# A change to a kernel

A Trainium2 kernel in raw Bass. Each change is traced through the code before it is run; then its result is given, and at the end why.

## The inputs

From the reference program:

~~~python
D_MODEL = 1024
BATCH = 1
SEQ = 1024
DEPTH = 1
PLE_DIM = 256
EPS = 1e-6
HG_HEADS = 4
HG_DK = 128
HG_DV = 128
HG_WIDTH = HG_HEADS * HG_DK
HG_CHUNK = 64
RET_HEADS = 4
RET_DK = 128
RET_DV = 256
RET_QK_WIDTH = RET_HEADS * RET_DK
RET_V_WIDTH = RET_HEADS * RET_DV
RET_CHUNK = 128
ROPE_BASE = 10000.0
IN_SPLITS = [HG_WIDTH, HG_WIDTH, HG_WIDTH, HG_WIDTH,
             RET_QK_WIDTH, RET_QK_WIDTH, RET_V_WIDTH, RET_V_WIDTH,
             D_MODEL, D_MODEL]
IN_TOTAL = sum(IN_SPLITS)
N_GROUPS = 4
EXPERTS_PER_GROUP = 8
N_EXPERTS = N_GROUPS * EXPERTS_PER_GROUP
TOP_K_IN_GROUP = 2
D_EXPERT = 256
kernel_name = 'hybrid_hgrn2_retention_hmoe_block'
_drawn_inputs = setup_inputs
def setup_inputs(seed: int = 0) -> dict:
    key = jax.random.key(seed)
    ks = jax.random.split(key, 24)
    f32 = jnp.float32
    def nrm(k, shape, fan):
        return jax.random.normal(k, shape, f32) * (fan ** -0.5)
    def gain(k, shape):
        return 1.0 + 0.02 * jax.random.normal(k, shape, f32)
    return {
        'x': jax.random.normal(ks[0], (BATCH, SEQ, D_MODEL), f32),
        'p': jax.random.normal(ks[1], (DEPTH, BATCH, SEQ, PLE_DIM), f32),
        'mix_norm': gain(ks[2], (DEPTH, D_MODEL)),
        'w_in': nrm(ks[3], (DEPTH, D_MODEL, IN_TOTAL), D_MODEL),
        'hg_lb_logits': 0.5 * jax.random.normal(ks[4], (DEPTH + 1, HG_WIDTH), f32),
        'hg_norm': gain(ks[5], (DEPTH, HG_DV)),
        'ret_norm': gain(ks[6], (DEPTH, RET_DV)),
        'w_branch_a': nrm(ks[7], (DEPTH, HG_WIDTH, D_MODEL), HG_WIDTH),
        'w_branch_b': nrm(ks[8], (DEPTH, RET_V_WIDTH, D_MODEL), RET_V_WIDTH),
        'w_out': nrm(ks[9], (DEPTH, D_MODEL, D_MODEL), D_MODEL),
        'ffn_norm': gain(ks[10], (DEPTH, D_MODEL)),
        'w_router_group': nrm(ks[11], (DEPTH, D_MODEL, N_GROUPS), D_MODEL),
        'b_router_group': 0.01 * jax.random.normal(ks[12], (DEPTH, N_GROUPS), f32),
        'w_router_expert': nrm(ks[13], (DEPTH, D_MODEL, N_EXPERTS), D_MODEL),
        'b_router_expert': 0.01 * jax.random.normal(ks[14], (DEPTH, N_EXPERTS), f32),
        'w_expert_gate': nrm(ks[15], (DEPTH, N_EXPERTS, D_MODEL, D_EXPERT), D_MODEL),
        'w_expert_up': nrm(ks[16], (DEPTH, N_EXPERTS, D_MODEL, D_EXPERT), D_MODEL),
        'w_expert_down': nrm(ks[17], (DEPTH, N_EXPERTS, D_EXPERT, D_MODEL), D_EXPERT),
        'ple_norm': gain(ks[18], (DEPTH, D_MODEL)),
        'w_ple_gate': nrm(ks[19], (DEPTH, D_MODEL, D_MODEL), D_MODEL),
        'w_ple_proj': nrm(ks[20], (DEPTH, PLE_DIM, D_MODEL), PLE_DIM),
        'final_norm': gain(ks[21], (D_MODEL,)),
    }
def setup_inputs(seed=0):
    import zlib
    import numpy as np
    out = dict(_drawn_inputs(seed))
    spreads = {}
    factors = {'hg_norm': 10.97,
     'ret_norm': 11.892,
     'b_router_group': 6.343,
     'b_router_expert': 14.468,
     'ple_norm': 64.0,
     'final_norm': 7.563,
     'ffn_norm': 3.167}
    for name, (base, spread) in spreads.items():
        noise = np.random.default_rng([zlib.crc32(name.encode()), seed]).standard_normal(out[name].shape)
        drawn = base * np.exp(spread * noise) if base else spread * noise
        out[name] = __import__('jax').numpy.asarray(drawn.astype(out[name].dtype))
    for name, factor in factors.items():
        out[name] = (out[name] * factor).astype(out[name].dtype)
    return out
~~~

## The kernel

This version passes the check below. Parts that the changes do not touch are left out, as marked.

~~~python
from contextlib import ExitStack
import numpy as np
import concourse.bass as bass
import concourse.mybir as mybir
F32 = mybir.dt.float32
F32R = mybir.dt.float32r
I32 = mybir.dt.int32
ALU = mybir.AluOpType
ACT = mybir.ActivationFunctionType
AX = mybir.AxisListType
P = 128
S = 1024
# ... lines 13 to 126 left out
    def load(self, sp, i, u, src, kt=KT):
# ... lines 128 to 141 left out
def normalised_values(nc, dram, kept):
    W, BLOCKS, QUARTERS = 512, (HI, RV, RV + 512), 4
    KQ = KT // QUARTERS
    with Memory(nc, "vals") as m:
# ... lines 146 to 157 left out
        consts = m.sem("consts")
        summed, mean_ok, rooted, rstd_ok = m.sem("summed"), m.sem("mean_ok"), m.sem("rooted"), m.sem("rstd_ok")
        scaled, turned_ok, hT_hi_ok, hT_lo_ok = m.sem("scaled"), m.sem("turned_ok"), m.sem("hT_hi_ok"), m.sem("hT_lo_ok")
        w_hi_ok, w_lo_ok, full = m.sem("w_hi_ok"), m.sem("w_lo_ok"), m.sem("full")
# ... lines 162 to 173 left out
        def _(sp):
            def load_x(t):
                sp.dma_start(x(t), dram["x"][t * P:(t + 1) * P, :]).then_inc(x_in[t], 16)
            def load_w(b, n):
                if b:
                    sp.wait_ge(w_hi_ok, 4 * (b - 1) + n + 1)
                src = dram["w_in"].rearrange("(k p) c -> p k c", p=P)[:, quarter(n), BLOCKS[b]:BLOCKS[b] + W]
                sp.dma_start(w_raw[:, b % 2, quarter(n), :], src).then_inc(w_in[n], 16)
            load_x(0)
            sp.dma_start(gain_row[:], dram["mix_norm_row"].to_broadcast([P, D])).then_inc(consts, 16)
            sp.dma_start(ident[:], dram["ident"]).then_inc(consts, 16)
            load_w(0, 0)
            load_x(1)
            for n in range(1, QUARTERS):
                load_w(0, n)
            for t in range(2, TT):
                load_x(t)
            for n in range(QUARTERS):
                load_w(1, n)
# ... lines 193 to 196 left out
            for n in range(QUARTERS):
                load_w(2, n)
# ... lines 199 to 251 left out
        def _(dve):
            def weights(b, n):
                dve.wait_ge(w_hi_ok, 4 * b + n + 1)
                raw = w_raw[:, b % 2, quarter(n), :]
                nc.vector.tensor_tensor(w_lo[:, b % 2, quarter(n), :], raw, w_hi[:, b % 2, quarter(n), :].bitcast(F32),
                                        ALU.subtract).then_inc(w_lo_ok, 1)
# ... lines 258 to 278 left out
            dve.wait_ge(consts, 32)
# ... lines 280 to 304 left out
        def _(pe):
# ... lines 306 to 313 left out
            def products(b, t, halfway=None):
                g = group(b, t)
                store_before(pe, g)
                for k in range(KT):
# ... lines 318 to 321 left out
                    if k % KQ == 0 and t == 0:
                        pe.wait_ge(w_lo_ok, 4 * b + k // KQ + 1)
# ... lines 324 to 329 left out
            pe.wait_ge(consts, 32)
# ... lines 331 to 351 left out
def hgrn_heads(nc, dram, kept):
# ... lines 353 to 355 left out
    with Memory(nc, "hgrn") as m:
# ... lines 357 to 371 left out
        consts, bound_d, bound, zeroed = m.sem("consts"), m.sem("bound_d"), m.sem("bound"), m.sem("zeroed")
# ... lines 373 to 402 left out
        def _(sp):
            sp.dma_start(masks[:], dram["hg_masks"]).then_inc(consts, 16)
            sp.dma_start(logits[:], dram["hg_lb_logits"]).then_inc(consts, 16)
# ... lines 406 to 468 left out
        def _(dve):
# ... lines 470 to 472 left out
            dve.wait_ge(consts, 32)
# ... lines 474 to 646 left out
                keys(i, 0)
                keys(i, 1)
                next_piece(early + 6)
                updates(i, 0)
                updates(i, 1)
                next_piece(early + 7)
                output(i, 0)
                output(i, 1)
def exchange_halves(sp, raw, swapped, copied, swap_ok, i):
    H = P // 2
    sp.wait_ge(copied, 2 * i + 2)
    sp.dma_start(swapped[0:H], raw[H:P]).then_inc(swap_ok, 16)
    sp.dma_start(swapped[H:P], raw[0:H]).then_inc(swap_ok, 16)
def retention_heads(nc, dram, kept):
    NC = TT
    with Memory(nc, "reten") as m:
        SUMS = TT // RET_HEADS
        sq = m.sb("sq", [P, 2, HALF])
        mean, root, rstd = m.sb("mean", [P, TT, HEADS - 1]), m.sb("root", [P, TT, HEADS - 1]), kept["rstd"]
        raw, swapped, copied, swap_ok = kept["raw"], kept["swapped"], kept["copied"], kept["swap_ok"]
        rot = m.sb("rot", [P, 2, S])
        q_in = m.sb("q_in", [P, S])
        k_tok = m.sb("k_tok", [P, NC, P])
        scores = m.sb("scores", [P, NC, P])
        state = m.sb("state", [P, NC, RET_DV])
        cos, sin = m.sb("cos", [P, S]), m.sb("sin", [P, S])
        intra = m.sb("intra", [P, RET_HEADS, P])
        inter = m.sb("inter", [P, RET_HEADS, P])
        to_state = m.sb("to_state", [P, RET_HEADS])
        decay = m.sb("decay", [P, RET_HEADS])
        sums = kept["sums"]
        keys_ps = m.ps("keys", [P, 4, P])
        pairs = m.ps("pairs", [P, 4, P])
        kv = m.ps("kv", [P, 2, RET_DV])
        outs = m.ps("outs", [P, 2, RET_DV])
        consts, zeroed = m.sem("consts"), m.sem("zeroed")
        T_bufs = [Board(nc, kept["start"]).pair(f"T_buf{n}", 197 + 2 * n, [P, HALF]) for n in range(4)]
        T_sum, T_hi_ok, T_lo_ok, T_out = m.sem("T_sum"), m.sem("T_hi_ok"), m.sem("T_lo_ok"), [m.sem(f"T_out{n}") for n in range(4)]
        projected = m.sem("projected")
        parts, rot_ok, q_in_ok = m.sem("parts"), m.sem("rot_ok"), m.sem("q_in_ok")
        k_turned, k_tok_ok = m.sem("k_turned"), m.sem("k_tok_ok")
        paired, scored = m.sem("paired"), m.sem("scored")
        kv_ok, state_ok = m.sem("kv_ok"), m.sem("state_ok")
        out_ok, out_stored = m.sem("out_ok"), m.sem("out_stored")
        squared, reduced = m.sem("squared"), m.sem("reduced")
        means, rooted, rstd_ok = m.sem("means"), m.sem("rooted"), kept["rstd_ok"]
        ring = Ring(nc, m, KT, P, projected, slots=kept["weight_slots"], asked=kept["asked"]["reten"],
                    split=kept["reten_split"])
        values, ident = kept["values"], kept["ident"]
        w_in = dram["w_in"].rearrange("(k p) c -> p k c", p=P)
        SU = NC - 1
        block = m.block()
        def outs_of(g):
            return keys_ps[:].rearrange("p a b -> p (a b)").rearrange("p (u v) -> p u v", u=2) if g % 2 else outs[:]
        def parts_of(i):
            parts = [(values[:, t, 0:HG_W], mean[:, t, 0:HG_HEADS], HG_DV) for t in range(SUMS * i, SUMS * i + SUMS)]
            if i:
                col = HG_W + (i - 1) * RET_DV
                parts += [(values[:, 2 * g:2 * g + 2, col:col + RET_DV], mean[:, 2 * g:2 * g + 2, HG_HEADS + i - 1], RET_DV)
                          for g in range(4)]
            return parts
        def T_high(act, i, n):
            at, buf, out = {1: (3, 2, 48 * i), 2: (5, 2, 48 * i + 16), 4: (7, 2, 48 * i + 32), 3: (10, 1, 32 * i + 16)}[n]
            act.wait_ge(T_sum, 10 * i + at)
            if out:
                act.wait_ge(T_out[buf], out)
            if n != 3 and (n != 1 or i):
                act.wait_ge(T_lo_ok, 4 * i + T_ORDER.index(n))
            nc.scalar.copy(T_bufs[buf][1][:], T_bufs[T_AT[n]][0][:]).then_inc(T_hi_ok, 1)
        def T_store(sp, i, n):
            nth, hi_at, lo_at = T_ORDER.index(n), (1 if n == 3 else 2), T_AT[n]
            for part, buf, ready in ((0, hi_at, T_hi_ok), (1, lo_at, T_lo_ok)):
                sp.wait_ge(ready, 4 * i + nth + 1)
                sp.dma_start(dram["quarter_sums"][n - 1, part, :, i, :], T_bufs[buf][1][:].bitcast(F32)).then_inc(T_out[buf], 16)
        T_ORDER = (1, 2, 4, 3)
        T_AT = {1: 0, 2: 1, 4: 3, 3: 0}
        def parts_before(i):
            return sum(len(parts_of(n)) for n in range(i))
        @block.sync
        def _(sp):
# ... lines 727 to 732 stand in the diff
                    exchange_halves(sp, raw, swapped, copied, swap_ok, i)
                if i + 2 == RET_HEADS:
                    ring.load(sp, i + 1, 0, w_in[:, :, HGATE:HGATE + P])
                    ring.load(sp, i + 1, 1, w_in[:, :, HGATE + P:HGATE + 2 * P])
                if i + 2 < RET_HEADS:
                    ring.load(sp, i + 1, 0, w_in[:, :, RQ + (i + 2) * RET_DK:RQ + (i + 3) * RET_DK])
# ... lines 739 to 745 stand in the diff
            for buf, stores in enumerate((2, 2, 3, 1)):
                sp.wait_ge(T_out[buf], 16 * stores * RET_HEADS)
        @block.scalar
        def _(act):
            def copies(i, u):
                act.wait_ge(rot_ok, 2 * i)
# ... lines 752 to 763 stand in the diff
                    if n == parts_before(i) + SUMS:
                        act.wait_ge(out_stored, 4 * i)
                    to = sq[:, n % 2, :]
                    nc.scalar.activation(to if len(src.shape) == 2 else to.rearrange("p (t c) -> p t c", t=2), src,
                                         ACT.Square).then_inc(squared, 1)
                keys(0)
# ... lines 770 to 777 stand in the diff
                        if i + 2 <= RET_HEADS:
                            ring.split_hi(act, i + 1, u)
                    else:
                        act.wait_ge(kept["asked"]["gate"][u], 16)
# ... lines 782 to 788 stand in the diff
                    nc.scalar.activation(root[:], mean[:], ACT.Sqrt).then_inc(rooted, 1)
                for g in range(4):
                    act.wait_ge(out_ok, 4 * i + g + 1)
                    nc.scalar.copy(values[:, 2 * g:2 * g + 2, HG_W + i * RET_DV:HG_W + (i + 1) * RET_DV],
                                   outs_of(g)).then_inc(out_stored, 1)
            for i in range(RET_HEADS):
                head(i)
        @block.vector
# ... lines 797 to 803 stand in the diff
                nc.vector.tensor_tensor(rot[:], raw[:], bc(cos[:], 1, 2), ALU.mult).then_inc(parts, 1)
            def by_sin(i):
                dve.wait_ge(swap_ok, 32 * i + 32)
                nc.vector.tensor_tensor(swapped[:], swapped[:], bc(sin[:], 1, 2), ALU.mult).then_inc(parts, 1)
# ... lines 808 to 815 stand in the diff
                    nc.vector.tensor_tensor(scores[:, 4 * half:4 * half + 4, :], pairs[:],
                                            intra[:, i:i + 1, :].to_broadcast([P, 4, P]), ALU.mult).then_inc(scored, 1)
                def states(g):
                    dve.wait_ge(kv_ok, 4 * i + g + 1)
                    for c in range(2 * g, min(2 * g + 2, SU)):
                        if c:
                            dve.wait_ge(state_ok, SU * i + c)
                        nc.vector.scalar_tensor_tensor(out=state[:, c + 1, :], in0=state[:, c, :],
                                                       scalar=decay[:, i:i + 1], in1=kv[:, c % 2, :],
                                                       op0=ALU.mult, op1=ALU.add).then_inc(state_ok, 1)
                def T_make(n, out, *terms):
                    out = T_bufs[out][0][:]
                    (a, b, op), rest = terms[0], terms[1:]
                    to.link(nc.vector.tensor_tensor(out, a, b, op))
                    for b, op in rest:
                        to.link(nc.vector.tensor_tensor(out, out, b, op))
                    assert to.n == 10 * i + n
                def T_low(n):
                    dve.wait_ge(T_hi_ok, 4 * i + T_ORDER.index(n) + 1)
                    buf = T_AT[n]
                    nc.vector.tensor_tensor(T_bufs[buf][1][:], T_bufs[buf][0][:],
                                            T_bufs[1 if n == 3 else 2][1][:].bitcast(F32), ALU.subtract).then_inc(T_lo_ok, 1)
                def T_begin():
                    if i:
                        dve.wait_ge(T_out[0], 32 * i)
                    T_make(3, 0, (B12[0], B11[0], ALU.subtract), (B12[1], ALU.add), (B11[1], ALU.subtract))
                    if i:
                        dve.wait_ge(T_out[1], 32 * i)
                    T_make(5, 1, (B22[0], T_bufs[0][0][:], ALU.subtract), (B22[1], ALU.add))
                def T_middle():
                    T_low(1)
                    if i:
# ... lines 848 to 854 stand in the diff
                    T_low(4)
                    T_low(3)
                B11, B12, B21, B22 = ([kept[name][:, 4 * k + i, r * HALF:(r + 1) * HALF].bitcast(F32)
                                       for name in ("hT_hi", "hT_lo")] for k in range(2) for r in range(2))
                def reduce():
                    for n, (_, sums_at, width) in enumerate(parts_of(i), parts_before(i)):
# ... lines 861 to 866 stand in the diff
                nc.vector.tensor_tensor(q_in[:].rearrange("p (n c) -> p n c", c=P),
                                        rot[:, 0, :].rearrange("p (n c) -> p n c", c=P),
                                        inter[:, i:i + 1, :].to_broadcast([P, NC, P]), ALU.mult).then_inc(q_in_ok, 1)
                reduce()
                score(0)
# ... lines 872 to 889 stand in the diff
                    by_cos(i + 1)
                states(2)
                if i + 1 < RET_HEADS:
                    ring.split_lo(dve, i + 1, 1)
                states(3)
                if i + 1 < RET_HEADS:
                    by_sin(i + 1)
                else:
                    for u in range(2):
                        dve.wait_ge(kept["gate_split"][0], u + 1)
                        nc.vector.tensor_tensor(ring.lo[:, u], ring.raw[:, u], ring.hi[:, u].bitcast(F32),
                                                ALU.subtract).then_inc(kept["gate_split"][1], 1)
                    dve.wait_ge(rooted, 1)
                    nc.vector.reciprocal(rstd[:, :, 0:HEADS - 1], root[:]).then_inc(rstd_ok, 1)
            for i in range(RET_HEADS):
                head(i)
        @block.tensor
        def _(pe):
            def project(i, u, halves=(0, 1)):
                if 0 in halves:
                    pe.wait_ge(copied, 2 if i == 1 else 2 * i - 1 + u)
                project_block(nc, pe, ring, kept, i - 1, u, sums[:, u], projected, halves)
            def chunk(t, c):
                return t[:, c * P:(c + 1) * P]
            def v_of(i, c):
                return values[:, c, HG_W + i * RET_DV:HG_W + (i + 1) * RET_DV]
            def head(i):
                def keys(half):
                    pe.wait_ge(rot_ok, 2 * i + 2)
                    if half:
                        pe.wait_ge(k_tok_ok, 2 * i + half)
                    elif i:
                        pe.wait_ge(out_stored, 4 * i)
                    for j in range(4):
                        mm = nc.tensor.transpose(keys_ps[:, j, :], chunk(rot[:, 1, :], 4 * half + j), ident[:])
                    mm.then_inc(k_turned, 1)
                def pair(half):
                    if half or i:
                        pe.wait_ge(scored, 2 * i + half)
                    for j in range(4):
                        c = 4 * half + j
                        mm = nc.tensor.matmul(pairs[:, j, :], chunk(rot[:, 1, :], c), chunk(rot[:, 0, :], c),
                                              start=True, stop=True)
                    mm.then_inc(paired, 1)
                def updates(g):
                    if g:
                        pe.wait_ge(state_ok, SU * i + 2 * g)
                    else:
                        pe.wait_ge(k_tok_ok, 2 * i + 2)
                        if i:
                            pe.wait_ge(state_ok, SU * i)
                    for c in range(2 * g, min(2 * g + 2, SU)):
                        mm = nc.tensor.matmul(kv[:, c % 2, :], k_tok[:, c, :], v_of(i, c), start=True, stop=True)
                    mm.then_inc(kv_ok, 1)
                def output(g):
                    if g >= 2 or (i and g == 0):
                        pe.wait_ge(out_stored, 4 * i + g - 1)
                    pe.wait_ge(scored, 2 * i + g // 2 + 1)
                    pe.wait_ge(q_in_ok, i + 1)
                    pe.wait_ge(state_ok, SU * i + 2 * g + 1)
                    for c in range(2 * g, 2 * g + 2):
                        nc.tensor.matmul(outs_of(g)[:, c % 2, :], scores[:, c, :], v_of(i, c), start=True, stop=False)
                        mm = nc.tensor.matmul(outs_of(g)[:, c % 2, :], chunk(q_in[:], c), state[:, c, :],
                                              start=False, stop=True)
                    mm.then_inc(out_ok, 1)
                if i == 0:
                    project(1, 0)
                    project(1, 1, (0,))
                else:
                    project(i + 1, 0, (0,))
                keys(0)
                pair(0)
                if i:
                    project(i + 1, 0, (1,))
                keys(1)
                pair(1)
                if i:
                    project(i + 1, 1, (0,))
                updates(0)
                project(i + 1, 1, (1,))
# ... lines 970 to 979 left out
def gate_heads(nc, dram, kept):
# ... lines 981 to 985 left out
    with Memory(nc, "gate") as m:
# ... lines 987 to 1003 left out
        consts = m.sem("consts")
# ... lines 1005 to 1010 left out
        w_sums, w_hi_ok, w_lo_ok = m.sem("w_sums"), m.sem("w_hi_ok"), m.sem("w_lo_ok")
# ... lines 1012 to 1049 left out
        def _(sp):
            sp.dma_start(hg_gain[:], dram["hg_norm"]).then_inc(consts, 16)
            sp.dma_start(ret_gain[:], dram["ret_norm"]).then_inc(consts, 16)
# ... lines 1053 to 1055 left out
            def load(p):
                for u, col in enumerate(couple_cols(p)):
                    if p:
                        sp.wait_ge(w_lo_ok, PARTS * (p - 1) + 6 + u)
# ... lines 1060 to 1073 left out
            sp.wait_ge(w_lo_ok, last + 6)
            sp.dma_start(ring.raw[:, 0, 0:4], dram["w_a"].rearrange("(k p) c -> p k c", p=P)[:, :, 0:P]).then_inc(merge_asked[0], 16)
            sp.wait_ge(w_lo_ok, last + 7)
# ... lines 1077 to 1161 left out
        def _(dve):
# ... lines 1163 to 1195 left out
            def low(p, i):
                g = PARTS * p + i
                dve.wait_ge(w_hi_ok, g + 1)
                V.tensor_tensor(slot(ring.lo, g), weight_part(i), slot(ring.hi, g).bitcast(F32), ALU.subtract).then_inc(w_lo_ok, 1)
# ... lines 1200 to 1217 left out
            dve.wait_ge(consts, 32)
# ... lines 1219 to 1279 left out
        def _(pe):
# ... lines 1281 to 1287 left out
            def product(p, i):
                g = PARTS * p + i
                pe.wait_ge(w_lo_ok, g + 1)
# ... lines 1291 to 1365 left out
def second_part(nc, dram, kept, out):
# ... lines 1367 to 1372 left out
    with Memory(nc, "two") as m:
# ... lines 1374 to 1385 left out
        w_loaded, (w_hi_ok, w_lo_ok) = kept["merge_asked"], kept["merge_split"]
# ... lines 1387 to 1436 left out
        consts, late_consts = m.sem("consts"), m.sem("late_consts")
# ... lines 1438 to 1516 left out
        def further(eng, n, before, body, after=None):
# ... lines 1518 to 1526 left out
        def _(dve):
# ... lines 1528 to 1532 left out
            def w_split(c, n):
                dve.wait_ge(w_hi_ok, 2 * c + n + 1)
                V.tensor_tensor(part_of(w_lo, c, n), part_of(w_raw, c, n), part_of(w_hi, c, n).bitcast(F32),
                                ALU.subtract).then_inc(w_lo_ok, 1)
# ... lines 1537 to 1660 left out
            dve.wait_ge(consts, 16 * 4)
# ... lines 1662 to 1869 left out
            def first_rstd(t):
                dve.wait_ge(summed3, t + 1)
                V.tensor_scalar(stat[:, 1, t:t + 1], stat[:, 0, t:t + 1], EPS, None, ALU.add).then_inc(mean3, 1)
                dve.wait_ge(rooted3, t + 1)
                V.reciprocal(stat[:, 3, t:t + 1], stat[:, 2, t:t + 1]).then_inc(rstd3, 1)
            def mix(t):
                u = t % 2
                if t < LEAD:
                    dve.wait_ge(proj_kept, LEAD)
                else:
                    dve.wait_ge(proj_mm, t + 1)
                for half in range(2):
                    cols = slice(half * HALF, (half + 1) * HALF)
                    products = kept_product(t)[:, cols] if t < LEAD else banks[:, 4 + 2 * u + half, :]
                    dve.wait_ge(gate_ok, 2 * t + half + 1)
                    V.tensor_tensor(gate[:, cols], products, gate[:, cols], ALU.mult).then_inc(mixed, 1)
                    dve.wait_ge(mixed, 4 * t + 2 * half + 1)
                    V.tensor_tensor(x2[:, t, cols], x2[:, t, cols], gate[:, cols], ALU.add).then_inc(mixed, 1)
            def last_mix():
                t, u = TT - 1, (TT - 1) % 2
                dve.wait_ge(proj_mm, t + 1)
                dve.wait_ge(stored[u], 16 * (t // 2))
                for n, (cols, _, bank, c) in enumerate(LAST_PARTS):
                    width = cols.stop - cols.start
                    dve.wait_ge(gate_ok, 2 * t + n + 1)
                    V.tensor_tensor(gate[:, cols], banks[:, bank, c:c + width], gate[:, cols], ALU.mult).then_inc(mixed, 1)
                    dve.wait_ge(mixed, 4 * t + 2 * n + 1)
                    V.tensor_tensor(x2[:, t, cols], x2[:, t, cols], gate[:, cols], ALU.add).then_inc(mixed, 1)
                    dve.wait_ge(mixed, 4 * t + 2 * n + 2)
                    V.tensor_tensor(res[:, u, cols], x2[:, t, cols], out_gain[:, cols], ALU.mult).then_inc(last_gain, 1)
                    if n == 1:
                        dve.wait_ge(summed4, 2 * t + 2)
                        V.tensor_scalar(stat[:, 4, t:t + 1], stat[:, 4, t:t + 1], stat[:, 5, t:t + 1], EPS,
                                        ALU.add, ALU.add).then_inc(last_part, 1)
                dve.wait_ge(summed4, 2 * t + 3)
                dve.wait_ge(last_part, 1)
                V.tensor_tensor(stat[:, 6, t:t + 1], stat[:, 4, t:t + 1], stat[:, 0, t:t + 1], ALU.add).then_inc(mean4, 1)
                dve.wait_ge(rooted4, t + 1)
                V.reciprocal(stat[:, 5, t:t + 1], stat[:, 7, t:t + 1]).then_inc(rstd4, 1)
                dve.wait_ge(rstd4, t + 1)
                dve.wait_ge(last_gain, 1)
                V.tensor_scalar(res[:, u, 0:HALF], res[:, u, 0:HALF], stat[:, 5, t:t + 1], None, ALU.mult).then_inc(res_ok, 1)
            def back(t):
                u = t % 2
                dve.wait_ge(summed4, 2 * t + 2)
                V.tensor_scalar(stat[:, 6, t:t + 1], stat[:, 4, t:t + 1], stat[:, 5, t:t + 1], EPS,
                                ALU.add, ALU.add).then_inc(mean4, 1)
                dve.wait_ge(rooted4, t + 1)
                V.reciprocal(stat[:, 4, t:t + 1], stat[:, 7, t:t + 1]).then_inc(rstd4, 1)
                dve.wait_ge(rstd4, t + 1)
                if t >= 2:
                    dve.wait_ge(stored[u], 16 * (t // 2))
                V.scalar_tensor_tensor(out=res[:, u, :], in0=x2[:, t, :], scalar=stat[:, 4, t:t + 1], in1=out_gain[:],
                                       op0=ALU.mult, op1=ALU.mult).then_inc(res_ok, 1)
            for n in range(3, FINALS):
                for k in range(2):
                    f_split(n, k)
            add_experts(0)
            low(0)
            add_experts(1)
            first_rstd(0)
            dve.wait_ge(out_gain_in, 16)
            for t in range(TT):
                if t + 1 < TT:
                    low(t + 1)
                    first_rstd(t + 1)
                if t == TT - 1:
                    last_mix()
                    continue
                mix(t)
                if t + 2 < TT:
                    add_experts(t + 2)
                back(t)
        @block.sync
        def _(sp):
            def load_sig(c):
                sp.wait_ge(sig_out, 16 * c + 16)
                for n in range(2):
                    sp.dma_start(sig[:, n].rearrange("p (h b) -> p h b", h=2), dram["sigs"][c, :, 2 * n:2 * n + 2, :]
                                 ).then_inc(sig_in[n], 16)
# ... lines 1950 to 1955 stand in the diff
            sp.dma_start(wo_raw[0][:], w_out[:, :, 0:256]).then_inc(wo_in[0], 16)
            for tile, name in ((iota, "iota"), (desc, "desc"), (ids, "pair_ids"), (ple_gain, "ple_norm")):
                sp.dma_start(tile[:], dram[name]).then_inc(consts, 16)
# ... lines 1959 to 1967 stand in the diff
            for t in range(TT):
                sp.dma_start(x2[:, t, :], dram["x"][t * P:(t + 1) * P, :]).then_inc(x_in[t], 16)
            for n in (1, 2):
                c, width = wo_cols[n]
                sp.dma_start(wo_raw[n][:], w_out[:, :, c:c + width]).then_inc(wo_in[n], 16)
            with nc.allow_non_contiguous_dma("router weights have 4 and 32 columns"):
                sp.dma_start(gain_col[:], dram["ffn_norm_col"]).then_inc(late_consts, 16)
                sp.dma_start(w_r[:, :, 0:G], dram["w_rg"].rearrange("(k p) c -> p k c", p=P)).then_inc(late_consts, 16)
                sp.dma_start(w_r[:, :, G:R], dram["w_re"].rearrange("(k p) c -> p k c", p=P)).then_inc(late_consts, 16)
                sp.dma_start(bias[:, 0:G], dram["b_rg"].to_broadcast([P, G])).then_inc(late_consts, 16)
                sp.dma_start(bias[:, G:R], dram["b_re"].to_broadcast([P, E])).then_inc(late_consts, 16)
            sp.dma_start(earlier[:], dram["earlier"]).then_inc(late_consts, 16)
            sp.dma_start(ones[:], dram["ones"]).then_inc(late_consts, 16)
            sp.dma_start(gain_row[:], dram["ffn_norm"].to_broadcast([P, D])).then_inc(late_consts, 16)
            sp.wait_ge(out_full, 4)
            chunks.load(sp, dram, 0)
            chunks.load(sp, dram, 1)
            sp.wait_ge(out_full, 8)
            chunks.load(sp, dram, 2)
            chunks.load(sp, dram, 3)
            sp.wait_ge(out_full, 16)
            for n in (4, 5):
                chunks.load(sp, dram, n)
            sp.wait_ge(routed, TT)
            for u in range(2):
                sp.wait_ge(rows_out[u], 16 * TT // 2)
            chunks.load(sp, dram, 6)
            sp.wait_ge(slots_ok, 1)
            sp.wait_ge(slots_mm, 2)
            for e in range(2):
                sp.wait_ge(gathered[e], 16)
            for n in (7, 8, 9, 10):
                chunks.load(sp, dram, n)
            for n in range(SLOTS, CHUNKS + FINALS):
                chunks.load(sp, dram, n)
            more_tiles = further_tiles(sp)
            def spill(j):
                sp.wait_ge(chunks.used, CHUNKS + j)
                e = sp.value_load(owner_i[0:1, bass.ds(j, 1)], min_val=0, max_val=EXPERTS - 1)
                src = dram["w_e"][0:CHUNKS * P, :].rearrange("(e c p) n -> e p c n", p=P, c=3)[bass.ds(e, 1)].rearrange(
                    "o p c n -> p (o c) n")
                for c in range(3):
                    sp.dma_start(chunks.raw(93 + c)[:], src[:, c, :]).then_inc(o["w_in"], 16)
            sp.wait_ge(chunks.used, CHUNKS)
            further(sp, more_tiles, lambda: sp.wait_ge(over_placed, marks["owners"]), spill, lambda: sp.wait_ge(results_ok, 1))
            scatter_waits(sp)
            for t in range(TT + 2):
                if t < TT:
                    u = t % 2
                    if t >= 2:
                        sp.wait_ge(added, added_by(t - 2))
                    for k in range(2):
                        sp.dma_start(r[:, u, k, :], dram["results"][k * S + t * P:k * S + (t + 1) * P, :]).then_inc(
                            rows_first if t == 0 and k == 0 else rows_in[u], 16)
                if t == 1:
                    sp.dma_start(out_gain[:], dram["final_norm"].to_broadcast([P, D])).then_inc(out_gain_in, 16)
                if t >= 2:
                    v = t - 2
                    cols = slice(0, HALF if v == TT - 1 else D)
                    sp.wait_ge(res_ok, v + 1)
                    sp.dma_start(out[v * P:(v + 1) * P, cols], res[:, v % 2, cols]).then_inc(stored[v % 2], 16)
            for u in range(2):
                sp.wait_ge(stored[u], 16 * TT // 2)
            sp.wait_ge(last_stored, 16)
        @block.scalar
        def _(act):
            A = nc.scalar
            def y_split(k):
                A.copy(y_hi[:, k, :].rearrange("p (a b) -> p a b", b=P), y_block(y_raw, k)).then_inc(y_hi_ok, 1)
            def w_split(c, n):
                act.wait_ge(w_loaded[n], 16 * c + 16)
                if c >= 2 or (n and c):
                    act.wait_ge(multiplied, products(c - 1, 1, 1) if n else products(c - 2, 0, 1))
                A.copy(part_of(w_hi, c, n), part_of(w_raw, c, n)).then_inc(w_hi_ok, 1)
            w_split(0, 1)
            for k in range(SPLIT_Y, KA + KB):
                y_split(k)
            act.wait_ge(last_sum, 1)
            A.activation(kept["staged"][:, 2:4], kept["sums"][:, 1], ACT.Sigmoid).then_inc(last_sig, 1)
            for c in range(last):
# ... lines 2048 to 2053 left out
            act.wait_ge(w_lo_ok, 2 * KT)
# ... lines 2055 to 2307 left out
        def _(pe):
            def tile(c):
                for n, (j0, kt) in enumerate(((0, KA), (KA, KB))):
# ... lines 2311 to 2314 left out
                    pe.wait_ge(w_lo_ok, 2 * c + n + 1)
# ... lines 2316 to 2695 left out
~~~

## The check

Each version is built for the chip and then run in the instruction-level simulator with its race detector on. The run must end, and the outputs must be finite and agree with the reference within bounds. A version can fail by a data race, a semaphore race, a deadlock, NaN or inf, wrong values, a read of memory that it has not written, or a refusal by the build. The simulator fills memory that was never written with NaN and refuses most reads of bytes that still belong to an earlier tile.

## Change 1, to the kernel above

~~~diff
--- before.py
+++ after.py
@@ -727,6 +727,8 @@
             for tile, name in ((cos, "cos"), (sin, "sin"), (intra, "ret_intra"), (inter, "ret_inter"),
                                (to_state, "ret_to_state"), (decay, "ret_decay")):
                 sp.dma_start(tile[:], dram[name]).then_inc(consts, 16)
+            T_store(sp, 0, 1)
+            T_store(sp, 0, 2)
             def head(i):
                 if i:
                     sp.wait_ge(rot_ok, 2 * i)
@@ -739,7 +741,7 @@
                     ring.load(sp, i + 1, 1, w_in[:, :, RK + (i + 2) * RET_DK:RK + (i + 3) * RET_DK])
                 if i + 1 == RET_HEADS:
                     ring.ask(sp, 2 * RET_HEADS, first_weights(dram, "gate"), kept["asked"]["gate"])
-                for n in T_ORDER:
+                for n in T_ORDER if i else T_ORDER[2:]:
                     T_store(sp, i, n)
             for i in range(RET_HEADS):
                 head(i)
@@ -752,12 +754,15 @@
                 act.wait_ge(swap_ok, 32 * i)
                 act.wait_ge(projected, 2 * i + u - 1)
                 nc.scalar.copy(raw[:, u, :], sums[:, u].rearrange("p a b -> p (a b)")).then_inc(copied, 1)
-            act.wait_ge(consts, 16 * 6)
             def head(i):
                 def keys(half):
                     act.wait_ge(k_turned, 2 * i + half + 1)
                     nc.scalar.activation(k_tok[:, 4 * half:4 * half + 4, :], keys_ps[:], ACT.Copy,
                                          scale=to_state[:, i:i + 1]).then_inc(k_tok_ok, 1)
+                if i == 0:
+                    T_high(act, i, 1)
+                    T_high(act, i, 2)
+                    act.wait_ge(consts, 16 * 6)
                 for n, (src, _, _) in enumerate(parts_of(i), parts_before(i)):
                     if n >= 2:
                         act.wait_ge(reduced, n - 1)
@@ -770,8 +775,6 @@
                 if i:
                     T_high(act, i, 1)
                 keys(1)
-                if i == 0:
-                    T_high(act, i, 1)
                 for u in range(2):
                     if i + 1 < RET_HEADS:
                         copies(i + 1, u)
@@ -782,7 +785,7 @@
                         act.wait_ge(projected, 2 * RET_HEADS - 1 + u)
                         nc.scalar.copy(ring.hi[:, u], ring.raw[:, u]).then_inc(kept["gate_split"][0], 1)
                     if u == 0:
-                        for n in (2, 4, 3):
+                        for n in (2, 4, 3) if i else (4, 3):
                             T_high(act, i, n)
                 if i + 1 == RET_HEADS:
                     act.wait_ge(means, 2)
@@ -797,7 +800,6 @@
         def _(dve):
             to = Steps(dve, T_sum)
             nc.vector.memset(state[:, 0, :], 0.0).then_inc(zeroed, 1)
-            dve.wait_ge(consts, 16 * 6)
             dve.wait_ge(zeroed, 1)
             def by_cos(i):
                 dve.wait_ge(copied, 2 * i + 2)
@@ -808,8 +810,6 @@
                 dve.wait_ge(parts, 2 * i + 2)
                 for u in range(2):
                     nc.vector.tensor_tensor(rot[:, u, :], rot[:, u, :], swapped[:, u, :], ALU.add).then_inc(rot_ok, 1)
-            by_cos(0)
-            by_sin(0)
             def head(i):
                 def score(half):
                     dve.wait_ge(paired, 2 * i + half + 1)
@@ -848,7 +848,8 @@
                         dve.wait_ge(T_out[3], 16 * i)
                     T_make(7, 3, (B21[0], T_bufs[1][0][:], ALU.subtract), (B21[1], ALU.add))
                 def T_third():
-                    T_low(2)
+                    if i:
+                        T_low(2)
                     dve.wait_ge(T_out[0], 32 * i + 16)
                     T_make(10, 0, (B22[0], B12[0], ALU.subtract), (B22[1], ALU.add), (B12[1], ALU.subtract))
                 def T_end():
@@ -861,6 +862,13 @@
                         dve.wait_ge(squared, n + 1)
                         nc.vector.reduce_sum(sums_at, sq[:, n % 2, :].rearrange("p (h c) -> p h c", c=width),
                                              AX.X).then_inc(reduced, 1)
+                if i == 0:
+                    T_begin()
+                    T_middle()
+                    T_low(2)
+                    dve.wait_ge(consts, 16 * 6)
+                    by_cos(0)
+                    by_sin(0)
                 if i:
                     dve.wait_ge(out_ok, 4 * i)
                 dve.wait_ge(rot_ok, 2 * i + 1)
@@ -872,18 +880,20 @@
                 if i:
                     T_begin()
                 score(1)
-                if i == 0:
-                    T_begin()
                 if i + 1 == RET_HEADS:
                     dve.wait_ge(reduced, parts_before(RET_HEADS))
                     for cols, width in ((slice(0, HG_HEADS), HG_DV), (slice(HG_HEADS, HEADS - 1), RET_DV)):
                         nc.vector.tensor_scalar(mean[:, :, cols], mean[:, :, cols], 1.0 / width, EPS,
                                                 ALU.mult, ALU.add).then_inc(means, 1)
-                T_middle()
+                if i:
+                    T_middle()
                 if i + 1 < RET_HEADS:
                     ring.split_lo(dve, i + 1, 0)
-                T_third()
+                if i:
+                    T_third()
                 states(0)
+                if i == 0:
+                    T_third()
                 T_end()
                 states(1)
                 if i + 1 < RET_HEADS:
@@ -1950,6 +1960,9 @@
             def load_w(c, n):
                 sp.dma_start(part_of(w_raw, c, n), w_ab[n][:, :, c * P:(c + 1) * P]).then_inc(w_loaded[n], 16)
             load_sig(0)
+            load_w(1, 0)
+            sp.wait_ge(w_lo_ok, 2)
+            load_w(1, 1)
             sp.wait_ge(last_sig, 1)
             sp.dma_start(dram["sigs"][KT - 1], kept["staged"]).then_inc(sig_out, 16)
             w_out = dram["w_out"].rearrange("(k p) c -> p k c", p=P)
@@ -1959,9 +1972,9 @@
             for c in range(1, KT):
                 if c >= 2:
                     sp.wait_ge(w_lo_ok, 2 * c - 3)
-                load_w(c, 0)
-                sp.wait_ge(w_lo_ok, 2 * c)
-                load_w(c, 1)
+                    load_w(c, 0)
+                    sp.wait_ge(w_lo_ok, 2 * c)
+                    load_w(c, 1)
                 sp.wait_ge(merged_ok, c)
                 load_sig(c)
             sp.wait_ge(multiplied, products(last, 1, 1))
~~~

### Trace

1. Hunks in order.
- Retention SP: T_store(0,1) and T_store(0,2) move ahead of head(0), whose loop shrinks to `T_ORDER[2:]` = (4, 3). Touches T_bufs 0, 1, 2, T_hi_ok, T_lo_ok, T_out.
- Retention ACT: the wait on consts moves into head(0), behind T_high(0,1) and T_high(0,2). The old T_high(0,1) after keys(1) goes, and the later tuple becomes (4, 3) for head 0.
- Retention DVE: the wait on consts, by_cos(0) and by_sin(0) move into head(0), behind T_begin, T_middle and T_low(2). T_third(0) drops its T_low(2) and follows states(0).
- Second part SP: load_w(1,0), a wait `w_lo_ok, 2` and load_w(1,1) move ahead of the last_sig wait. Trip c = 1 of the loop keeps only merged_ok and load_sig(1).

2. T steps for head 0 on DVE. T_make(3, 0) has three links, T_make(5, 1) two, T_make(7, 3) two, T_make(10, 0) three. `assert to.n == 10 * i + n` meets 3, 5, 7, 10 in that order, and head 1 starts from 10 as before. T_low order is 1, 2, 4, 3, so T_lo_ok 1 to 4 still match `T_ORDER.index`. T_begin, T_middle and `B11, B12, B21, B22` are all bound in head before the new `if i == 0` block, so names resolve.

3. Can the early chain start? T_make(3, 0) reads only kept hT parts, which an earlier phase writes; no retention constant is involved. ACT's T_high(0,1) waits `T_sum` 3, has out = 0 and skips T_lo_ok, then copies buf 0 to buf 2: T_hi_ok 1. DVE's T_low(1) waits T_hi_ok 1, subtracts into buf 0: T_lo_ok 1. SP, having issued six constant DMAs, passes T_hi_ok 1 and stores buf 2 (T_out[2] = 16), then passes T_lo_ok 1 and stores buf 0 (T_out[0] = 16). T_high(0,2) waits T_sum 5, T_out[2] 16, T_lo_ok 1 and copies buf 1 to buf 2: T_hi_ok 2. T_low(2) makes T_lo_ok 2. T_store(0,2) brings T_out[2] to 32 and T_out[1] to 16. Each wait has its producer already issued; had the stores stayed in head(0), the loads ahead of them could have mattered, but they do not here.

4. Are the buffer reuses ordered? Buf 2 is overwritten by T_high(0,2) after its store (T_out[2] 16) and after T_low(1) read it (T_lo_ok 1). Buf 1 is changed by T_low(2) after the ACT copy read it (T_hi_ok 2); T_make(7) read it earlier on the same engine, the same pair in the same order as the old T_middle, T_third. Under the Trainium skill the consecutive read-after-writes of this chain on DVE need a wait or an explicit drain: T_make's links run through Steps, whose body is left out and whose use inside the chain is unchanged. T_make(10) overwrites buf 0 after `dve.wait_ge(T_out[0], 32 * i + 16)`, so the store has landed.

5. Second half of head 0. T_high(0,4) needs T_sum 7, T_out[2] 32, T_lo_ok 2, all reached early. T_high(0,3) needs T_sum 10 and T_out[1] 16. T_sum 10 now lies behind states(0), a new dependence: does it close a cycle? states(0) needs kv_ok 1, from updates(0), which needs k_tok_ok 2. ACT issues keys(0) and keys(1) before T_high(0,3). On PE, before updates(0) stand project(1,0), project(1,1,(0,)), keys and pair; pair(1) needs scored 1 from score(0), which precedes. DVE's split_lo(1,0) before states(0) needs the hi part, and ACT calls `ring.split_hi(act, i + 1, u)` with u = 0 before the (4, 3) loop. copies(1,0) needs projected 1, from project(1,0). No edge returns to T_high(0,3), so that cycle is absent. T_end then waits T_hi_ok 3 and 4; SP stores them.

6. Moved consts waits. On DVE the first reads of cos and sin are in by_cos(0) and by_sin(0), after `dve.wait_ge(consts, 16 * 6)`; intra, inter and decay follow. On ACT the only printed constant is to_state in keys, after the ACT wait. The squares read values, untouched. by_cos(0) needs copied 2 and by_sin(0) swap_ok 32: head(0) on SP exchanges nothing because of `if i`, so an earlier phase supplies these, and the delayed stores cannot hold them back.

7. SP head 0 is delayed by the two stores. Its ring loads serve slot i + 1 = 1; PE's first projections use `i - 1` = 0, asked earlier. Those loads come once T_lo_ok is 2, which needs none of them. Heads 1 to 3 keep the old order: for i = 1 T_begin waits T_out[0] 32 (quarters 1 and 3) and T_out[1] 32, from stores (0,2) lo and (0,3) hi; the final counts 2, 2, 3, 1 per head hold.

8. T_bufs sit at `197 + 2 * n` on the board and are written earlier in the phase. Could another live buffer share those bytes until by_sin(0)? They must survive all four heads beside raw, swapped, rot, the ring and the constants, which are used in every head too. Only leftovers of the preceding phase could collide; the ends of phases lie in left-out code.

9. Second part. load_w(1,0) formerly had no slot wait of its own: for c >= 2 the wait 2c - 3 names tile c - 2, so part 0 has two raw slots and tile 1 does not overwrite tile 0. What did last_sig give it? ACT order: w_split(0,1), y_split and the Sigmoid. Does raw slot (1,0) overlay y_raw? DVE's low halves of y would also read it and last_sig never ordered those, so an overlay is unlikely. w_loaded[0]: a wait for 16 and an increment to 32 must be ordered. ACT here starts at w_split(0,1), so (0,0) was awaited in the gate phase; ordering to this SP rests on the phase boundary, not printed.

10. load_w(1,1) keeps `sp.wait_ge(w_lo_ok, 2)`, so raw (0,1) has been read and the wait on w_loaded[1] 16 met. New: the constants iota to ple_norm and the last sig store now follow that wait. w_lo_ok 2 needs ACT's first instruction, w_split(0,1), whose load was asked in the gate phase, and DVE's w_split(0,1). If DVE awaited consts 64 first, this would hang; the DVE main order is left out, so no cycle is shown. Before the change `load_w(1, 1)` came after those DMAs.

11. Loop: c = 1 waits merged_ok 1 and loads sig 1; c = 2 waits w_lo_ok 1, loads (2,0), waits 4, loads (2,1); c = 7 waits 11 and 14. Every tile is loaded once, with 16 per part in order.

12. Weighing. No printed line yields a race, cycle or stale value. The riskiest new access is T_high(0,2) writing buf 2 so early, closed by `act.wait_ge(T_out[buf], out)` and the T_lo_ok wait. Remaining doubt lies in DVE's consts order and the phase boundary before load_w(1,0). The forecast is a pass.

Verdict before the run: it passes the check (chance of passing: 77 in 100).

### Result

The version passed the check. It also gave the right result on a Trainium2 chip.

## Why change 1 passed

A near version deadlocked:

~~~text
DeadlockException: Deadlock detected!
simulate(): machine quiescent with 20 timeline(s) still parked — deadlock:
  Core 0: ACT waits for SP, SP waits for DVE, DVE waits for ACT.
  The program has branches, so an instruction said to be still to come may never run.
  Core 0: ACT is stuck at I-3100 (EventSemaphore, just before kernel.py:137): mix_reten_asked0 (Sem102) is 
~~~

From that version to this one:

~~~diff
--- before.py
+++ after.py
@@ -849,5 +849,6 @@
                     T_make(7, 3, (B21[0], T_bufs[1][0][:], ALU.subtract), (B21[1], ALU.add))
                 def T_third():
-                    T_low(2)
+                    if i:
+                        T_low(2)
                     dve.wait_ge(T_out[0], 32 * i + 16)
                     T_make(10, 0, (B22[0], B12[0], ALU.subtract), (B22[1], ALU.add), (B12[1], ALU.subtract))
@@ -865,4 +866,5 @@
                     T_begin()
                     T_middle()
+                    T_low(2)
                     dve.wait_ge(consts, 16 * 6)
                     by_cos(0)
~~~

The easiest place to break is the hoisted `T_store(sp, 0, 2)`. SP now issues it before head(0), so its `sp.wait_ge(ready, 4 * i + nth + 1)` on T_lo_ok 2 stands ahead of `ring.load(sp, i + 1, 0, ...)`. The line that keeps it right is the early `T_low(2)` in the `if i == 0:` block, paired with `if i:` around the one in `T_third`. It needs only T_hi_ok 2, which ACT gives after T_sum 5, T_out[2] 16 and T_lo_ok 1, none of which needs a head(0) load.

In the near version `T_low(2)` stayed in `T_third`, behind `ring.split_lo(dve, i + 1, 0)`. DVE's split needs ACT's `ring.split_hi(act, i + 1, u)`, ACT needs the weights that SP loads, and SP sits at T_lo_ok 2, which only that `T_low(2)` raises. The message gives this ring, ACT on SP, SP on DVE, DVE on ACT, with ACT stuck at mix_reten_asked0. It does not print the semaphores of SP and DVE; likely they are T_lo_ok and the split's. The ring's bodies are left out. The rule comes from the code and the message: a wait in an engine's queue delays everything after it on that queue.

The trace in hindsight. The forecast was right. Step 3 decided it, with step 7's "Those loads come once T_lo_ok is 2, which needs none of them": the near version breaks exactly that independence. Step 5 noted that split_lo precedes states(0) but did not follow split_hi back to SP's load. Step 12 named `T_high(0,2)` as the riskiest access, while the near run points to where `T_low(2)` stands.

Steps 4, 8, 9 and 10 rested in part on left-out lines: the Steps body, what shares the T_bufs' bytes, the boundary before `load_w(1,0)`, and the DVE main order around its wait on consts. The pass settles the possible hang in step 10 and, for the checker, the race doubts in 8 and 9; the chip run adds a right result.

To carry over. When stores with waits are hoisted ahead of loads on one engine's queue, check that the producers they wait for also come before any work on the other engines that depends on those loads.
